# A change to a kernel

A Trainium2 kernel in Tile. Each change is traced through the code before it is run; then its result is given, and at the end why.

## The inputs

From the reference program:

~~~python
D_MODEL = 2048
BATCH = 1
SEQ = 256
DEPTH = 1
DEC_BATCH = 1
DEC_SEQ = 32
PAST_LEN = 128
CHUNK = 64
A_DK = 128
A_DV = 128
A_W = D_MODEL // 2
A_HEADS = A_W // A_DK
B_W = D_MODEL // 2
B_HEADDIM = 64
B_HEADS = B_W // B_HEADDIM
B_GROUPS = 2
B_DSTATE = 128
CONV_W = 4
B_CONV_DIM = B_W + 2 * B_GROUPS * B_DSTATE
C_W = D_MODEL // 2
C_GROUPS = 4
CMLP_CHUNK = 128
N_BRANCH = 3
D_FF = 4 * D_MODEL
IN_SIZES = (A_W, A_W, A_W, A_W, B_W, B_CONV_DIM, B_HEADS, C_W, C_W, N_BRANCH * D_MODEL)
IN_TOTAL = 4 * A_W + B_W + B_CONV_DIM + B_HEADS + 2 * C_W + N_BRANCH * D_MODEL
NORM_EPS = 1e-6
LB_FLOOR = 1e-30
kernel_name = 'hybrid_hgrn2_ssd_gmlp_stream_step'
~~~

The reference program's inputs, by name, type and shape:

~~~text
x_prompt: float32 [1, 256, 2048]
x_sample: float32 [1, 32, 2048]
state_hgrn: float32 [1, 1, 8, 128, 128]
state_ssm: float32 [1, 1, 16, 64, 128]
state_conv: float32 [1, 1, 3, 1536]
c_prompt: float32 [1, 2048]
c_sample: float32 [1, 2048]
norm1_g: float32 [1, 2048]
norm2_g: float32 [1, 2048]
w_mod: float32 [1, 2048, 12288]
b_mod: float32 [1, 12288]
w_in: float32 [1, 2048, 14864]
hgrn_lb: float32 [1, 1024]
hgrn_onorm_g: float32 [1, 1024]
ssm_conv_w: float32 [1, 4, 1536]
ssm_conv_b: float32 [1, 1536]
ssm_dt_bias: float32 [1, 16]
ssm_a_log: float32 [1, 16]
ssm_d: float32 [1, 16]
ssm_onorm_g: float32 [1, 1024]
cmlp_ln_g: float32 [1, 1024]
cmlp_ln_b: float32 [1, 1024]
cmlp_ws: float32 [1, 4, 128, 128]
cmlp_bs: float32 [1, 4, 128]
w_branch: float32 [1, 3072, 2048]
w_out: float32 [1, 2048, 2048]
w_up: float32 [1, 2048, 8192]
w_down: float32 [1, 8192, 2048]
final_g: float32 [2048]
~~~

## The kernel

This version passes the check below.

~~~python
from contextlib import ExitStack
from itertools import chain
import concourse.bass as bass
import concourse.tile as tile
from concourse import mybir
from concourse.masks import make_identity
from concourse._compat import with_exitstack
F32 = mybir.dt.float32
F32R = mybir.dt.float32r
U8 = mybir.dt.uint8
AF = mybir.ActivationFunctionType
ALU = mybir.AluOpType
PSUM = bass.MemoryType.PSUM
P = 128
D = 2048
NB = D // P
SEQ, DEC = 256, 32
T = SEQ + DEC
TX = T + 2
CH = ((0, 128), (128, 128), (256, 32))
SEGS = ((0, SEQ, 0), (SEQ, DEC, 1))
AH = 8
BH, BP, BG = 16, 64, 2
CVB = 12
DFF = 8192
EPS = 1e-6
LN2_50 = 34.657359027997264
COL_Q, COL_F, COL_I, COL_G = 0, 1024, 2048, 3072
COL_Z, COL_XBC, COL_DT = 4096, 5120, 6656
COL_U, COL_V, COL_GATE = 6672, 7696, 8720
@with_exitstack
def tile_step(ctx, tc, io, outs):
    nc = tc.nc
    V, S, G, TE = nc.vector, nc.scalar, nc.gpsimd, nc.tensor
    const = ctx.enter_context(tc.tile_pool(name="const", bufs=1))
    wpool = ctx.enter_context(tc.tile_pool(name="wpool", bufs=3))
    hpool = ctx.enter_context(tc.tile_pool(name="hpool", bufs=3 * NB))
    pmain = ctx.enter_context(tc.tile_pool(name="pmain", bufs=4, space=PSUM))
    paux = ctx.enter_context(tc.tile_pool(name="paux", bufs=2, space=PSUM))
    PRIO = 2500
    MTAG = ("raw", 5)
    MOD_PARTS = (2, 4, 3, 5)
    RA, RB, RC = 0.46, 0.46, 0.25
    MODR = 1.5
    RAW, WHI, WLO = 5, 3, 3
    EVB = 6
    EVP = 1500
    uid = [0]
    def nm(s):
        uid[0] += 1
        return f"{s}_{uid[0]}"
    def aux():
        return paux.tile([P, 512], F32, tag="aux", name=nm("aux"))
    mctx = ctx.enter_context(ExitStack())
    mconst = mctx.enter_context(tc.tile_pool(name="mconst", bufs=1))
    blk = mctx.enter_context(tc.tile_pool(name="blk", bufs=33))
    tmp = mctx.enter_context(tc.tile_pool(name="tmp", bufs=8))
    sml = mctx.enter_context(tc.tile_pool(name="sml", bufs=2))
    def bt(name, n=T):
        return blk.tile([P, n], F32, tag="blk", name=nm(name))
    def ht(name, dt=F32R):
        return hpool.tile([P, TX], dt, tag="h", name=nm(name))
    def tt(name, n=T):
        return tmp.tile([P, n], F32, tag="tmp", name=nm(name), padded_shape=[P, 296])
    def et(name):
        return tmp.tile([P, T], F32, tag="ev", name=nm(name), padded_shape=[P, 296], bufs=EVB)
    def t3(name):
        return blk.tile([P, 3, P], F32, tag="t3", name=nm(name), bufs=12)
    def t1(name):
        return sml.tile([P, P], F32, tag="t1", name=nm(name), bufs=6)
    ident = const.tile([P, P], F32, name="ident")
    make_identity(nc, ident)
    ones = const.tile([P, P], F32, name="ones")
    G.memset(ones, 1.0)
    eps_c = const.tile([P, 1], F32, name="eps_c")
    G.memset(eps_c, EPS)
    triu = const.tile([P, P], F32, name="triu")
    G.affine_select(out=triu, in_=ones, pattern=[[1, P]], compare_op=ALU.is_ge,
                    fill=0.0, base=0, channel_multiplier=-1)
    rst = const.tile([P, TX], F32, name="rst")
    G.memset(rst, 1.0)
    for c0, _ in CH:
        G.memset(rst[:, c0:c0 + 1], 0.0)
    selm = const.tile([P, 2], F32, name="selm")
    V.tensor_copy(out=selm, in_=ident[:, 0:2])
    for q in range(1, 4):
        V.tensor_add(out=selm, in0=selm, in1=ident[:, 32 * q:32 * q + 2])
    lv_masks = {}
    def level_mask(pool, L):
        m = t1("lvm")
        if L == 1:
            V.tensor_copy(out=m, in_=ident)
        else:
            h = L // 2
            n = P // L
            G.memset(m, 1.0)
            if n > 1:
                G.affine_select(out=m, in_=m, pattern=[[-L, n], [0, L]], compare_op=ALU.is_ge,
                                fill=0.0, base=0, channel_multiplier=1)
            G.affine_select(out=m, in_=m, pattern=[[L, n], [0, L]] if n > 1 else [[0, L]], compare_op=ALU.is_ge,
                            fill=0.0, base=h - 1, channel_multiplier=-1)
            G.affine_select(out=m, in_=m, pattern=[[0, n], [1, L]] if n > 1 else [[1, L]], compare_op=ALU.is_ge,
                            fill=0.0, base=-h, channel_multiplier=0)
        mu = pool.tile([P, P], U8, name=f"lvm{L}")
        V.tensor_copy(out=mu, in_=m)
        lv_masks[L] = mu
    crow = t1("crow")[0:32]
    with tc.high_priority(offset=2 * PRIO):
        nc.sync.dma_start(out=crow[0:16], in_=io["c_prompt"].rearrange("o (k p) -> (o k) p", p=P))
        nc.sync.dma_start(out=crow[16:32], in_=io["c_sample"].rearrange("o (k p) -> (o k) p", p=P))
    cT = const.tile([P, NB, 32], F32, name="cT")
    V.memset(cT, 0.0)
    with tc.high_priority(offset=2 * PRIO):
        ps = aux()
        TE.transpose(ps[:, 0:32], crow, ident[0:32, 0:32])
        S.activation(out=cT[:, :, 0:2].rearrange("p k s -> p s k"),
                     in_=ps[:, 0:32].rearrange("p (s k) -> p s k", s=2), func=AF.Silu)
    xrow = {}
    def load_x(engines, small):
        for i in range(6):
            w = min(3, NB - 3 * i) * P
            for c, (t0, n) in enumerate(CH[:2]):
                xrow[c, i] = t3("xt").rearrange("p a b -> p (a b)")[:, 0:w]
                engines[i // 3].dma_start(out=xrow[c, i], in_=io["x_prompt"][0, t0:t0 + n, i * 3 * P:i * 3 * P + w])
        for i in range(8):
            xrow[2, i] = small("xs", 2 * P)[0:DEC]
            G.dma_start(out=xrow[2, i], in_=io["x_sample"][0, :, i * 2 * P:(i + 1) * 2 * P])
    def transpose_x(j):
        ps = aux()
        for c, (t0, n) in enumerate(CH):
            i, k = divmod(j, 2 if c == 2 else 3)
            TE.transpose(ps[:, t0:t0 + n], xrow[c, i][:, k * P:(k + 1) * P], ident[0:n, 0:n])
        return ps
    with tc.high_priority(offset=2 * PRIO):
        load_x((S, nc.sync), bt)
    off = {}
    lists = ([("b_mod", 96), ("norm1_g", 16), ("norm2_g", 16)],
             [("hgrn_lb", 8), ("hgrn_onorm_g", 8), ("ssm_conv_w", 48), ("ssm_conv_b", 12), ("ssm_onorm_g", 8),
              ("cmlp_ln_g", 8), ("cmlp_ln_b", 8), ("final_g", 16)])
    pcols = []
    def load_params(i):
        tot = sum(n for _, n in lists[i])
        rows = t1("prow")[0:tot]
        r = 0
        for name, n in lists[i]:
            ap = io[name]
            if name == "ssm_conv_w":
                src = ap.rearrange("o j (k p) -> (o j k) p", p=P)
            elif name == "final_g":
                src = ap.rearrange("(k p) -> k p", p=P)
            else:
                src = ap.rearrange("o (k p) -> (o k) p", p=P)
            if i:
                G.dma_start(out=rows[r:r + n], in_=src)
            else:
                with tc.high_priority(offset=2 * PRIO):
                    nc.sync.dma_start(out=rows[r:r + n], in_=src)
            off[name] = (i, r)
            r += n
        cols = const.tile([P, tot], F32, name=f"pcol{i}")
        ps = aux()
        TE.transpose(ps[:, 0:tot], rows, ident[0:tot, 0:tot])
        V.tensor_copy(out=cols, in_=ps[:, 0:tot])
        pcols.append(cols)
    load_params(0)
    def par(name, j, n=1):
        i, r = off[name]
        return pcols[i][:, r + j:r + j + n]
    mod = const.tile([P, 6 * NB, 2], F32, name="mod")
    wm = io["w_mod"][0].rearrange("(k p) n -> p k n", p=P)
    def mod_stream(units):
        for u, (c0, w) in enumerate(units):
            ps = paux.tile([P, 512], F32, tag="modps", name=nm("modps"), bufs=2)
            nk = 1024 // w
            for q in range(NB // nk):
                with tc.high_priority(offset=PRIO):
                    raw = wpool.tile([P, nk, w], F32, tag="raw", name=nm("raw"), bufs=RAW)
                    nc.sync.dma_start(out=raw, in_=wm[:, nk * q:nk * (q + 1), c0:c0 + w])
                for i in range(nk):
                    k = nk * q + i
                    cg = k % 4
                    TE.matmul(ps[32 * cg:32 * cg + 32, 0:w], cT[:, k, :], raw[:, i, :],
                              start=k < 4, stop=k >= 12)
                if q == NB // nk - 1:
                    with tc.high_priority(offset=PRIO):
                        sb = wpool.tile([P, 512], F32, tag="modsb", name=nm("modsb"), bufs=1)
                        S.copy(out=sb[:, 0:w], in_=ps[:, 0:w])
                    mod_tail.append((c0 // P, w // P, ps, sb))
                if q == 1:
                    mod_flush()
                yield
        mod_flush()
    def mod_parts(parts):
        for part in parts:
            for half in range(2):
                ps = paux.tile([P, 512], F32, tag="modps", name=nm("modps"), bufs=2)
                c0 = part * D + half * 1024
                for k in range(NB):
                    with tc.high_priority(offset=PRIO):
                        raw = wpool.tile([P, 1024], F32, tag=MTAG[0], name=nm("mraw"), bufs=MTAG[1])
                        nc.sync.dma_start(out=raw, in_=wm[:, k, c0:c0 + 1024])
                    for cg in range(4):
                        TE.matmul(ps[32 * cg:32 * cg + 32, 0:256], cT[:, k, :], raw[:, cg * 256:(cg + 1) * 256],
                                  start=k == 0, stop=k == NB - 1)
                    if k == 1:
                        mod_flush()
                    yield
                with tc.high_priority(offset=PRIO):
                    sb = wpool.tile([P, 256], F32, tag="modsb", name=nm("modsb"), bufs=1)
                    S.copy(out=sb, in_=ps[:, 0:256])
                mod_tail.append((part * NB + half * 8, 0, ps, sb))
        mod_flush()
    mod_tail = []
    def mod_flush():
        while mod_tail:
            j, n, ps, sb = mod_tail.pop()
            if n:
                for b in range(n):
                    TE.matmul(ps[:, 2 * b:2 * b + 2], sb[:, b * P:(b + 1) * P], selm, start=True, stop=True)
                V.tensor_tensor(out=mod[:, j:j + n, :],
                                in0=ps[:, 0:2 * n].rearrange("p (b s) -> p b s", s=2),
                                in1=par("b_mod", j, n).unsqueeze(2).to_broadcast([P, n, 2]), op=ALU.add)
            else:
                for b in range(2):
                    TE.transpose(ps[:, b * P:(b + 1) * P], sb[:, b * P:(b + 1) * P], ident)
                v = ps[:, 0:2 * P].rearrange("p (b g r) -> p g b r", b=2, r=32)
                m = mod[:, j:j + 8, :].rearrange("p (g b) s -> p g b s", b=2)
                V.tensor_tensor(out=m, in0=v[:, :, :, 0:2], op=ALU.add,
                                in1=par("b_mod", j, 8).rearrange("p (g b) -> p g b", b=2).unsqueeze(3)
                                .to_broadcast([P, 4, 2, 2]))
    KG = ((0, 2), (2, 2), (4, 2), (6, 2), (8, 4), (12, 4))
    boot = [(part * D + k0 * P, nk * P) for k0, nk in KG for part in (0, 1)]
    mods = chain(mod_stream(boot), mod_parts(MOD_PARTS))
    mod_count = [0]
    def mod_steps(n):
        for _ in range(n):
            next(mods, None)
            mod_count[0] += 1
    def mod_drain(last):
        todo = 4 * NB + 2 * NB * (MOD_PARTS.index(last) + 1) + 2
        while mod_count[0] < todo:
            mod_steps(1)
    def product(w2d, col0, ncols, ahi, alo, evac, row0=0, n=T):
        evac2 = lambda j0, pts: [evac(j0 + b, p) for b, p in enumerate(pts)]
        nk = len(ahi)
        wv = w2d[row0:row0 + nk * P, :].rearrange("(k p) n -> p k n", p=P)
        for c0 in range(0, ncols, 256):
            product_group(wv, col0 + c0, nk, ahi, alo, evac2, c0 // P, n)
    ticks, mod_rate = [0.0], [RA]
    def product_part(wv, cols, k0, nk, ahi, alo, accs, first):
        with tc.high_priority(offset=PRIO):
            raw = wpool.tile([P, nk, 1024 // nk], F32, tag="raw", name=nm("raw"), bufs=RAW)
            for n, c in enumerate(cols):
                nc.sync.dma_start(out=raw[:, :, n * 256:(n + 1) * 256], in_=wv[:, k0:k0 + nk, c:c + 256])
            whi, wlo = halves(raw)
        pts = [pmain.tile([P, T], F32, tag="mm", name=nm("mm")) for _ in accs]
        for b, pt in enumerate(pts):
            cs = slice(b * P, (b + 1) * P)
            for i in range(nk):
                k = k0 + i
                TE.matmul(pt, whi[:, i, cs], alo[k], start=i == 0, stop=False)
                TE.matmul(pt, whi[:, i, cs], ahi[k], start=False, stop=False)
                TE.matmul(pt, wlo[:, i, cs], ahi[k], start=False, stop=i == nk - 1)
        with tc.high_priority(offset=EVP):
            for acc, pt in zip(accs, pts):
                if first:
                    S.copy(out=acc, in_=pt)
                else:
                    V.tensor_add(out=acc, in0=acc, in1=pt)
    def halves(raw):
        whi = wpool.tile(list(raw.shape), F32R, tag="whi", name=nm("whi"), bufs=WHI)
        wlo = wpool.tile(list(raw.shape), F32R, tag="wlo", name=nm("wlo"), bufs=WLO)
        S.copy(out=whi, in_=raw)
        V.tensor_sub(out=wlo, in0=raw, in1=whi)
        return whi, wlo
    def weights(wv, col, q):
        with tc.high_priority(offset=PRIO):
            raw = wpool.tile([P, 4, 256], F32, tag="raw", name=nm("raw"), bufs=RAW)
            nc.sync.dma_start(out=raw, in_=wv[:, q:q + 4, col:col + 256])
            return halves(raw)
    def product_group(wv, col, nk, ahi, alo, evac, j0, n=T):
        pts = [pmain.tile([P, n], F32, tag="mm", name=nm("mm")) for _ in range(2)]
        for q in range(0, nk, 4):
            whi, wlo = weights(wv, col, q)
            for b in range(2):
                cs = slice(b * P, (b + 1) * P)
                for i in range(4):
                    k = q + i
                    TE.matmul(pts[b], whi[:, i, cs], alo[k], start=k == 0, stop=False)
                    TE.matmul(pts[b], whi[:, i, cs], ahi[k], start=False, stop=False)
                    TE.matmul(pts[b], wlo[:, i, cs], ahi[k], start=False, stop=k == nk - 1)
            ticks[0] += mod_rate[0]
            mod_steps(int(ticks[0]))
            ticks[0] %= 1
        with tc.high_priority(offset=EVP):
            evac(j0, pts)
    rsb = bt("rsb")
    st = sml.tile([P, 3, 10], F32, tag="xst", name="xst", bufs=1)
    V.memset(st, 0.0)
    with tc.high_priority(offset=PRIO):
        for i in range(8):
            for c, src in ((c, xrow.get((c, i))) for c in range(3)):
                if src is not None:
                    n, w = src.shape
                    junk = aux()
                    S.activation(out=junk[0:n, 0:w], in_=src, func=AF.Square, accum_out=st[0:n, c, i:i + 1])
    mod_steps(8)
    V.tensor_reduce(out=st[:, :, 8], in_=st[:, :, 0:8], axis=mybir.AxisListType.X, op=ALU.add)
    S.activation(out=st[:, :, 9], in_=st[:, :, 8], func=AF.Sqrt, scale=1.0 / D, bias=eps_c)
    V.reciprocal(out=st[:, :, 8], in_=st[:, :, 9])
    ps = aux()
    for c, (t0, n) in enumerate(CH):
        TE.matmul(ps[:, t0:t0 + n], st[0:n, c, 8:9].to_broadcast([n, P]), ident[0:n, 0:n],
                  start=True, stop=True)
    V.tensor_copy(out=rsb[:, 0:T], in_=ps[:, 0:T])
    xn = {}
    def make_xn(k0, nk):
        for j in range(k0, k0 + nk):
            ps = transpose_x(j)
            xn[j] = ht("xn", F32)[:, 0:T]
            V.tensor_mul(out=xn[j], in0=ps[:, 0:T], in1=rsb[:, 0:T])
    s1 = const.tile([P, NB, 2], F32, name="s1")
    s2 = const.tile([P, NB, 2], F32, name="s2")
    def mod_scale(dst, name, part, j0, n):
        V.scalar_tensor_tensor(out=dst[:, j0:j0 + n, :], in0=mod[:, part * NB + j0:part * NB + j0 + n, :],
                               scalar=1.0, in1=par(name, j0, n).unsqueeze(2).to_broadcast([P, n, 2]),
                               op0=ALU.add, op1=ALU.mult)
    hhi, hlo = [], []
    def make_h(k0, nk):
        mod_flush()
        mod_scale(s1, "norm1_g", 1, k0, nk)
        for j in range(k0, k0 + nk):
            hf = tt("hf")
            for t0, n, s in SEGS:
                la = S.activation(out=hf[:, t0:t0 + n], in_=xn[j][:, t0:t0 + n], func=AF.Identity,
                             scale=s1[:, j, s:s + 1], bias=mod[:, j, s:s + 1])
            hi, lo = ht("hhi")[:, 0:T], ht("hlo")[:, 0:T]
            V.tensor_copy(out=hi, in_=hf)
            last = V.tensor_sub(out=lo, in0=hf, in1=hi)
            hhi.append(hi)
            hlo.append(lo)
        return last.ins, la.ins
    win = io["w_in"][0]
    wv_in = win.rearrange("(k p) n -> p k n", p=P)
    lbt = mconst.tile([P, 6, AH], F32, name="lbt")
    lb, lnlb, ln1m, om, cdf = (lbt[:, i] for i in range(5))
    def setup_a():
        for L in (128, 64, 32, 16, 8, 4, 2, 1):
            level_mask(const, L)
        tq = lbt[:, 5]
        V.tensor_sub(out=tq, in0=par("hgrn_lb", 0, AH), in1=par("hgrn_lb", 0, AH))
        S.activation(out=tq, in_=tq, func=AF.Exp)
        V.reciprocal(out=lb, in_=tq)
        V.tensor_mul(out=tq, in0=tq, in1=lb)
        V.tensor_sub(out=lb, in0=tq, in1=tq)
        V.tensor_scalar(out=tq, in0=lb, scalar1=1e-30, scalar2=float(2.0 ** 50), op0=ALU.max, op1=ALU.mult)
        S.activation(out=lnlb, in_=tq, func=AF.Ln)
        V.tensor_scalar_add(out=lnlb, in0=lnlb, scalar1=-LN2_50)
        V.tensor_scalar(out=om, in0=lb, scalar1=-1.0, scalar2=1.0, op0=ALU.mult, op1=ALU.add)
        S.activation(out=ln1m, in_=om, func=AF.Ln)
        V.tensor_sub(out=cdf, in0=ln1m, in1=lnlb)
    bA, kA, qA, gA, vA = {}, {}, {}, {}, {}
    def evac_f(h0, pts):
        hs = range(len(pts))
        az, l1, sp = ([et(x) for _ in pts] for x in ("az", "l1", "sp"))
        for i in hs:
            S.activation(out=az[i], in_=pts[i], func=AF.Abs)
        ld = tc.keep_in_program_order(S.preload_act_table_set("natural_log_exp_and_others"))
        with tc.issue_after(ld.ins):
            for i in hs:
                S.activation(out=az[i], in_=az[i], func=AF.Exp, scale=-1.0)
            for i in hs:
                S.activation(out=l1[i], in_=az[i], func=AF.Ln, bias=1.0)
                V.scalar_tensor_tensor(out=sp[i], in0=pts[i], scalar=0.0, in1=l1[i], op0=ALU.max, op1=ALU.add)
                V.scalar_tensor_tensor(out=l1[i], in0=pts[i], scalar=0.0, in1=l1[i], op0=ALU.min, op1=ALU.subtract)
            for i in hs:
                h, ls, dd = h0 + i, l1[i], az[i]
                S.activation(out=dd, in_=ls, func=AF.Abs, bias=cdf[:, h:h + 1])
                S.activation(out=dd, in_=dd, func=AF.Exp, scale=-1.0)
                S.activation(out=dd, in_=dd, func=AF.Ln, bias=1.0)
                kA[h] = bt("kA")
                S.activation(out=kA[h], in_=sp[i], func=AF.Exp, scale=-1.0, bias=ln1m[:, h:h + 1])
                V.tensor_scalar(out=ls, in0=ls, scalar1=ln1m[:, h:h + 1], scalar2=lnlb[:, h:h + 1],
                                op0=ALU.add, op1=ALU.max)
                V.tensor_add(out=ls, in0=ls, in1=dd)
                bA[h] = bt("bA")
                V.tensor_tensor_scan(out=bA[h], data0=rst[:, 0:T], data1=ls, initial=0.0, op0=ALU.mult, op1=ALU.add)
    def to_tokens(dst, src):
        pt = aux()
        for c, (t0, n) in enumerate(CH):
            TE.transpose(pt[0:n, c * P:(c + 1) * P], src[:, t0:t0 + n], ident)
        S.copy(out=dst[:, 0:2], in_=pt[:, 0:2 * P].rearrange("p (c f) -> p c f", c=2))
        V.tensor_copy(out=dst[0:DEC, 2], in_=pt[0:DEC, 2 * P:3 * P])
    def evac_i(h, ps):
        iv = et("iv")
        S.copy(out=iv, in_=ps)
        vA[h] = t3("vA")
        to_tokens(vA[h], iv)
    def evac_q(h, ps):
        qA[h] = bt("qA")
        S.activation(out=qA[h], in_=ps, func=AF.Silu)
    def evac_g(h, ps):
        gA[h] = bt("gA")
        S.activation(out=gA[h], in_=ps, func=AF.Silu)
    oA = {}
    def mixer_a(h):
        q, k, b = qA[h], kA[h], bA[h]
        att = tt("att")
        G.memset(att, 0.0)
        for L in (1, 2, 4, 8, 16, 32, 64, 128):
            W = T if L <= 32 else SEQ
            if L > 1:
                n, hf = W // L, L // 2
                v3 = lambda a: a[:, 0:W].rearrange("p (n l) -> p n l", l=L)
                br = v3(b)[:, :, hf - 1:hf].to_broadcast([P, n, hf])
                z = tt("z")
                zv = v3(z)
                V.tensor_tensor(out=zv[:, :, 0:hf], in0=br, in1=v3(b)[:, :, 0:hf], op=ALU.subtract)
                V.tensor_tensor(out=zv[:, :, hf:L], in0=v3(b)[:, :, hf:L], in1=br, op=ALU.subtract)
                S.activation(out=z[:, 0:W], in_=z[:, 0:W], func=AF.Exp)
                V.tensor_tensor(out=zv[:, :, 0:hf], in0=zv[:, :, 0:hf], in1=v3(k)[:, :, 0:hf], op=ALU.mult)
                V.tensor_tensor(out=zv[:, :, hf:L], in0=zv[:, :, hf:L], in1=v3(q)[:, :, hf:L], op=ALU.mult)
                zl, zr = z, z
            else:
                zl, zr = k, q
            pa = aux()
            for c, (t0, m) in enumerate(CH):
                if t0 < W:
                    TE.matmul(pa[0:m, t0:t0 + m], zl[:, t0:t0 + m], zr[:, t0:t0 + m], start=True, stop=True)
            mk = lv_masks[L]
            V.copy_predicated(out=att[:, 0:SEQ].rearrange("p (c t) -> p c t", t=P),
                              mask=mk.unsqueeze(1).to_broadcast([P, 2, P]),
                              data=pa[:, 0:SEQ].rearrange("p (c t) -> p c t", t=P))
            if W == T:
                V.copy_predicated(out=att[0:DEC, SEQ:T], mask=mk[0:DEC, 0:DEC], data=pa[0:DEC, SEQ:T])
        eb = tt("eb")
        S.activation(out=eb[:, 128:T], in_=b[:, 128:T], func=AF.Exp)
        qe = tt("qe")
        V.tensor_mul(out=qe[:, 128:T], in0=eb[:, 128:T], in1=q[:, 128:T])
        kd = tt("kd")
        for c, (t0, n) in enumerate(CH):
            S.activation(out=kd[:, t0:t0 + n], in_=b[:, t0:t0 + n], func=AF.Exp, scale=-1.0,
                         bias=b[:, t0 + n - 1:t0 + n])
        V.tensor_mul(out=kd, in0=kd, in1=k)
        kt = t3("kt")
        to_tokens(kt, kd)
        sA = t1("sA")
        G.dma_start(out=sA, in_=io["state_hgrn"][0, 0, h])
        pst = aux()
        for c, (t0, n) in enumerate(CH):
            TE.matmul(pst[:, c * P:(c + 1) * P], kt[0:n, c], vA[h][0:n, c], start=True, stop=True)
        st = [t1("stA") for _ in range(3)]
        V.tensor_copy(out=st[0], in_=pst[:, 0:P])
        V.scalar_tensor_tensor(out=st[1], in0=st[0], scalar=eb[:, 255:256], in1=pst[:, P:2 * P],
                               op0=ALU.mult, op1=ALU.add)
        V.scalar_tensor_tensor(out=st[2], in0=sA, scalar=eb[:, 287:288], in1=pst[:, 2 * P:3 * P],
                               op0=ALU.mult, op1=ALU.add)
        G.dma_start(out=outs[2][0, 0, h], in_=st[1])
        G.dma_start(out=outs[5][0, 0, h], in_=st[2])
        po = aux()
        for c, (t0, n) in enumerate(CH):
            TE.matmul(po[:, t0:t0 + n], vA[h][0:n, c], att[0:n, t0:t0 + n], start=True, stop=c == 0)
            if c:
                TE.matmul(po[:, t0:t0 + n], st[0] if c == 1 else sA, qe[:, t0:t0 + n], start=False, stop=True)
        sq = tt("sq")
        S.activation(out=sq, in_=po[:, 0:T], func=AF.Square)
        r = inv_rms(sq, 1.0 / P)
        oA[h] = q
        V.scalar_tensor_tensor(out=oA[h], in0=po[:, 0:T], scalar=par("hgrn_onorm_g", h), in1=r[:, 0:T],
                               op0=ALU.mult, op1=ALU.mult)
        V.tensor_mul(out=oA[h], in0=oA[h], in1=gA[h])
    def inv_rms(sq, scale):
        pq = aux()
        TE.matmul(pq[:, 0:T], ones, sq[:, 0:T], start=True, stop=True)
        r = tt("rms")
        S.activation(out=r[:, 0:T], in_=pq[:, 0:T], func=AF.Sqrt, scale=scale, bias=eps_c)
        V.reciprocal(out=r[:, 0:T], in_=r[:, 0:T])
        return r
    each = lambda ev: (lambda j0, pts: [ev(j0 + b, p) for b, p in enumerate(pts)])
    def split_y(ys):
        his, los = [], []
        for j in range(8):
            hi, lo = ht("yhi")[:, 0:T], ht("ylo")[:, 0:T]
            S.copy(out=hi, in_=ys[j])
            V.tensor_sub(out=lo, in0=ys[j], in1=hi)
            his.append(hi)
            los.append(lo)
        return his, los
    HX = T + 6
    xbc = {}
    cstT = mconst.tile([P, 36], F32, name="cstT")
    def setup_conv():
        cst = sml.tile([36, P], F32, tag="cst", name="cst", bufs=1)
        G.dma_start(out=cst, in_=io["state_conv"][0, 0].rearrange("t (k p) -> (t k) p", p=P))
        ps = aux()
        TE.transpose(ps[:, 0:36], cst, ident[0:36, 0:36])
        V.tensor_copy(out=cstT, in_=ps[:, 0:36])
    cnew = mconst.tile([P, 2, 3, CVB], F32, name="cnew")
    def evac_xbc(j, ps):
        xp = tmp.tile([P, HX], F32, tag="ev", name=nm("xp"), padded_shape=[P, 296], bufs=EVB)
        G.memset(xp[:, 0:3], 0.0)
        S.copy(out=xp[:, 3:3 + SEQ], in_=ps[:, 0:SEQ])
        G.tensor_copy(out=xp[:, 259:262], in_=cstT.rearrange("p (t k) -> p t k", k=CVB)[:, :, j])
        S.copy(out=xp[:, 262:HX], in_=ps[:, SEQ:T])
        G.tensor_copy(out=cnew[:, 0, :, j], in_=xp[:, 256:259])
        G.tensor_copy(out=cnew[:, 1, :, j], in_=xp[:, 291:294])
        cv = tmp.tile([P, 291], F32, tag="ev", name=nm("cv"), padded_shape=[P, 296], bufs=EVB)
        V.tensor_scalar(out=cv, in0=xp[:, 0:291], scalar1=par("ssm_conv_w", j), scalar2=par("ssm_conv_b", j),
                        op0=ALU.mult, op1=ALU.add)
        for i in range(1, 4):
            V.scalar_tensor_tensor(out=cv, in0=xp[:, i:i + 291], scalar=par("ssm_conv_w", i * CVB + j), in1=cv,
                                   op0=ALU.mult, op1=ALU.add)
        xbc[j] = bt("xbc")
        S.activation(out=xbc[j][:, 0:SEQ], in_=cv[:, 0:SEQ], func=AF.Silu)
        S.activation(out=xbc[j][:, SEQ:T], in_=cv[:, 259:291], func=AF.Silu)
    zB = {}
    def evac_z(j, ps):
        zB[j] = bt("zB")
        S.activation(out=zB[j], in_=ps, func=AF.Silu)
    def pair_rows(out, j, rows):
        for a in range(2):
            TE.matmul(out[a * BP:(a + 1) * BP], ident[0:BH, 2 * j + a:2 * j + a + 1].to_broadcast([BH, BP]), rows,
                      start=True, stop=True)
    dtc = mconst.tile([BH, 4], F32, name="dtc")
    dcol = mconst.tile([P, BH // 2], F32, name="dcol")
    def setup_dt():
        with nc.allow_non_contiguous_dma("16 values each"):
            G.dma_start(out=dtc[:, 0:1], in_=io["ssm_dt_bias"].rearrange("o h -> h o"))
            G.dma_start(out=dtc[:, 1:2], in_=io["ssm_a_log"].rearrange("o h -> h o"))
            G.dma_start(out=dtc[:, 2:3], in_=io["ssm_d"].rearrange("o h -> h o"))
        S.activation(out=dtc[:, 3:4], in_=dtc[:, 1:2], func=AF.Exp)
        V.tensor_scalar_mul(out=dtc[:, 3:4], in0=dtc[:, 3:4], scalar1=-1.0)
        ps = aux()
        for j in range(BH // 2):
            pair_rows(ps[:, j:j + 1], j, dtc[:, 2:3])
        V.tensor_copy(out=dcol, in_=ps[:, 0:BH // 2])
    dts = {}
    def do_dt():
        wdt = tmp.tile([P, NB, BH], F32, tag="tmp", name="wdt")
        with nc.allow_non_contiguous_dma("16 columns"):
            G.dma_start(out=wdt, in_=win[:, COL_DT:COL_DT + BH].rearrange("(k p) n -> p k n", p=P))
        wh = tmp.tile([P, NB, BH], F32R, tag="tmp", name="wdth")
        wl = tmp.tile([P, NB, BH], F32R, tag="tmp", name="wdtl")
        S.copy(out=wh, in_=wdt)
        V.tensor_sub(out=wl, in0=wdt, in1=wh)
        ps = aux()
        for k in range(NB):
            TE.matmul(ps[0:BH, 0:T], wh[:, k], hlo[k], start=k == 0, stop=False)
            TE.matmul(ps[0:BH, 0:T], wh[:, k], hhi[k], start=False, stop=False)
            TE.matmul(ps[0:BH, 0:T], wl[:, k], hhi[k], start=False, stop=k == NB - 1)
        z, l1, dt, dd = (tt(x)[0:BH, :] for x in ("zdt", "ldt", "dt", "ddt"))
        ac, ea = (mconst.tile([BH, T], F32, name=x) for x in ("acum", "eacum"))
        S.activation(out=z, in_=ps[0:BH, 0:T], func=AF.Identity, bias=dtc[:, 0:1])
        S.activation(out=l1, in_=z, func=AF.Abs)
        S.activation(out=l1, in_=l1, func=AF.Exp, scale=-1.0)
        S.activation(out=l1, in_=l1, func=AF.Ln, bias=1.0)
        V.scalar_tensor_tensor(out=dt, in0=z, scalar=0.0, in1=l1, op0=ALU.max, op1=ALU.add)
        V.tensor_scalar_mul(out=l1, in0=dt, scalar1=dtc[:, 3:4])
        V.tensor_tensor_scan(out=ac, data0=rst[0:BH, 0:T], data1=l1, initial=0.0, op0=ALU.mult, op1=ALU.add)
        for c, (t0, n) in enumerate(CH):
            S.activation(out=dd[:, t0:t0 + n], in_=ac[:, t0:t0 + n], func=AF.Exp, scale=-1.0,
                         bias=ac[:, t0 + n - 1:t0 + n])
        V.tensor_mul(out=dd, in0=dd, in1=dt)
        S.activation(out=ea[:, 128:T], in_=ac[:, 128:T], func=AF.Exp)
        pt = aux()
        for c, (t0, n) in enumerate(CH):
            for i, a in enumerate((dt, ac, dd)):
                o = (c * 3 + i) * BH
                TE.transpose(pt[0:n, o:o + BH], a[:, t0:t0 + n], ident[0:BH, 0:BH])
        tkm = mconst.tile([P, 3, 3, BH], F32, name="tkm")
        V.tensor_copy(out=tkm[:, 0:2], in_=pt[:, 0:6 * BH].rearrange("p (c i h) -> p c i h", c=2, i=3))
        V.tensor_copy(out=tkm[0:DEC, 2], in_=pt[0:DEC, 6 * BH:9 * BH].rearrange("p (i h) -> p i h", i=3))
        eal = mconst.tile([P, 2, BH], F32, name="eal")
        dg = mconst.tile([BH, 2, BH], F32, name="dg")
        for i, col in enumerate((255, 287)):
            V.tensor_scalar_mul(out=dg[:, i], in0=ident[0:BH, 0:BH], scalar1=ea[:, col:col + 1])
        pe = aux()
        TE.matmul(pe[:, 0:2 * BH], ones[0:BH, :], dg.rearrange("p i h -> p (i h)"), start=True, stop=True)
        V.tensor_copy(out=eal, in_=pe[:, 0:2 * BH].rearrange("p (i h) -> p i h", i=2))
        dts.update(ac=ac, ea=ea, tkm=tkm, eal=eal)
    ssB = {}
    cbB, btB = {}, {}
    def mixer_b_cb(g):
        Bf, Cf = xbc[8 + g], xbc[10 + g]
        pc = aux()
        for c, (t0, n) in enumerate(CH):
            TE.matmul(pc[0:n, t0:t0 + n], Bf[:, t0:t0 + n], Cf[:, t0:t0 + n], start=True, stop=True)
        cb = cbB[g] = bt("cb")
        V.tensor_tensor(out=cb[:, 0:SEQ].rearrange("p (c t) -> p c t", t=P),
                        in0=pc[:, 0:SEQ].rearrange("p (c t) -> p c t", t=P),
                        in1=triu.unsqueeze(1).to_broadcast([P, 2, P]), op=ALU.mult)
        V.tensor_tensor(out=cb[0:DEC, SEQ:T], in0=pc[0:DEC, SEQ:T], in1=triu[0:DEC, 0:DEC], op=ALU.mult)
        btB[g] = t3("btk")
        to_tokens(btB[g], Bf)
    def mixer_b(j):
        g = j // 4
        ac, ea, tkm, eal = (dts[n] for n in ("ac", "ea", "tkm", "eal"))
        Cf, cb, btk = xbc[10 + g], cbB[g], btB[g]
        ssm_rows = lambda ap: ap[0, 0].rearrange("(j a) p n -> j (a p) n", a=2)[j]
        sin = t1("sin")
        G.dma_start(out=sin, in_=ssm_rows(io["state_ssm"]))
        pi = aux()
        TE.transpose(pi[:, 0:P], sin, ident)
        snT = t1("snT")
        S.copy(out=snT, in_=pi[:, 0:P])
        px = aux()
        xdt, xdd, st = t3("xdt"), t3("xdd"), t3("stB")
        for c, (t0, n) in enumerate(CH):
            TE.transpose(px[0:n, c * P:(c + 1) * P], xbc[j][:, t0:t0 + n], ident)
        for i, dst in ((0, xdt), (2, xdd)):
            h2 = lambda a: a.rearrange("p c (h d) -> p c h d", d=BP)
            V.tensor_tensor(out=h2(dst[:, 0:2]), in0=h2(px[:, 0:256].rearrange("p (c f) -> p c f", c=2)),
                            in1=tkm[:, 0:2, i, 2 * j:2 * j + 2].unsqueeze(3).to_broadcast([P, 2, 2, BP]), op=ALU.mult)
            V.tensor_tensor(out=h2(dst[0:DEC, 2:3]), in0=h2(px[0:DEC, 256:384].rearrange("p (c f) -> p c f", c=1)),
                            in1=tkm[0:DEC, 2:3, i, 2 * j:2 * j + 2].unsqueeze(3).to_broadcast([DEC, 1, 2, BP]),
                            op=ALU.mult)
        pn = aux()
        for c, (t0, n) in enumerate(CH):
            TE.matmul(pn[:, c * P:(c + 1) * P], btk[0:n, c], xdd[0:n, c], start=True, stop=True)
        S.copy(out=st[:, 0], in_=pn[:, 0:P])
        for c in (1, 2):
            src = st[:, 0] if c == 1 else snT
            V.tensor_tensor(out=st[:, c].rearrange("p (h d) -> p h d", d=BP),
                            in0=src.rearrange("p (h d) -> p h d", d=BP),
                            in1=eal[:, c - 1, 2 * j:2 * j + 2].unsqueeze(2).to_broadcast([P, 2, BP]), op=ALU.mult)
        V.tensor_add(out=st[:, 1:3], in0=st[:, 1:3], in1=pn[:, P:3 * P].rearrange("p (c n) -> p c n", c=2))
        pf = aux()
        for i in range(2):
            TE.transpose(pf[:, i * P:(i + 1) * P], st[:, 1 + i], ident)
        so = [t1("so") for _ in range(2)]
        for i, o in ((0, 3), (1, 6)):
            S.copy(out=so[i], in_=pf[:, i * P:(i + 1) * P])
            G.dma_start(out=ssm_rows(outs[o]), in_=so[i])
        py = aux()
        for a in range(2):
            hh = 2 * j + a
            pa = aux()
            TE.matmul(pa[:, 0:T], ident[0:BH, hh:hh + 1].to_broadcast([BH, P]), ac, start=True, stop=True)
            m = tt("m")
            for c, (t0, n) in enumerate(CH):
                V.tensor_scalar(out=m[0:n, t0:t0 + n], in0=pa[0:n, t0:t0 + n],
                                scalar1=tkm[0:n, c, 1, hh:hh + 1], scalar2=0.0, op0=ALU.subtract, op1=ALU.min)
            for n, t0, w in ((P, 0, SEQ), (DEC, SEQ, DEC)):
                S.activation(out=m[0:n, t0:t0 + w], in_=m[0:n, t0:t0 + w], func=AF.Exp)
                V.tensor_mul(out=m[0:n, t0:t0 + w], in0=m[0:n, t0:t0 + w], in1=cb[0:n, t0:t0 + w])
            for c, (t0, n) in enumerate(CH):
                TE.matmul(py[a * BP:(a + 1) * BP, t0:t0 + n], xdt[0:n, c, a * BP:(a + 1) * BP], m[0:n, t0:t0 + n],
                          start=True, stop=True)
        po = aux()
        TE.matmul(po[:, 0:P], st[:, 0], Cf[:, 128:256], start=True, stop=True)
        TE.matmul(po[:, P:160], snT, Cf[:, 256:T], start=True, stop=True)
        pair_rows(po[:, 160:320], j, ea[:, 128:T])
        e2 = tt("e2")
        S.copy(out=e2[:, 0:160], in_=po[:, 160:320])
        V.tensor_mul(out=e2[:, 0:160], in0=e2[:, 0:160], in1=po[:, 0:160])
        y = xbc[j]
        V.scalar_tensor_tensor(out=y, in0=y, scalar=dcol[:, j:j + 1], in1=py[:, 0:T], op0=ALU.mult, op1=ALU.add)
        V.tensor_add(out=y[:, 128:T], in0=y[:, 128:T], in1=e2[:, 0:160])
        V.tensor_mul(out=y, in0=y, in1=zB[j])
        sq = tt("sq")
        S.activation(out=sq, in_=y, func=AF.Square)
        if j % 4 == 0:
            ssB[g] = bt("ssB")
            G.tensor_copy(out=ssB[g], in_=sq[:, 0:T])
        else:
            G.tensor_add(out=ssB[g], in0=ssB[g], in1=sq[:, 0:T])
        if j % 4 == 3:
            r = inv_rms(ssB[g], 1.0 / 512)
            for i in range(4 * g, 4 * g + 4):
                V.scalar_tensor_tensor(out=xbc[i], in0=xbc[i], scalar=par("ssm_onorm_g", i), in1=r[:, 0:T],
                                       op0=ALU.mult, op1=ALU.mult)
    merged, mhi, mlo = {}, {}, {}
    G0 = 8
    sg0 = {}
    def evac_gate0(j, ps):
        sg0[j] = ps
        S.activation(out=sg0[j], in_=ps, func=AF.Sigmoid)
    def branch(kk, first, y, last=False):
        yhi, ylo = split_y(y)
        wv_b = io["w_branch"][0][kk * 1024:(kk + 1) * 1024, :].rearrange("(k p) n -> p k n", p=P)
        sg = sg0 if first else {}
        def evac_gate(j, ps):
            sg[j] = et("sg")
            S.activation(out=sg[j], in_=ps, func=AF.Sigmoid)
        def evac_y(j, ps):
            if first:
                merged[j] = sg[j] if j < G0 else bt("mrg")
                V.tensor_mul(out=merged[j], in0=sg[j], in1=ps)
            else:
                V.tensor_mul(out=sg[j], in0=sg[j], in1=ps)
                V.tensor_add(out=merged[j], in0=merged[j], in1=sg[j])
                if last:
                    mhi[j] = blk.tile([P, T], F32R, tag="blk", name=nm("mhi"))
                    S.copy(out=mhi[j], in_=merged[j])
                    mlo[j] = blk.tile([P, T], F32R, tag="blk", name=nm("mlo"))
                    V.tensor_sub(out=mlo[j], in0=merged[j], in1=mhi[j])
        for j0 in range(0, NB, 2):
            if j0 not in sg:
                product_group(wv_in, COL_GATE + kk * D + j0 * P, NB, hhi, hlo, each(evac_gate), j0)
            product_group(wv_b, j0 * P, 8, yhi, ylo, each(evac_y), j0)
            yield
    def steps(gen, n):
        for _ in range(n):
            next(gen, None)
    wsT = mconst.tile([P, 4, P], F32, name="wsT")
    bsb = mconst.tile([P, 4, P], F32, name="bsb")
    def setup_c():
        wsr = [t1("wsr") for _ in range(4)]
        for g in range(4):
            G.dma_start(out=wsr[g], in_=io["cmlp_ws"][0, g])
        ps = aux()
        for g in range(4):
            TE.transpose(ps[:, g * P:(g + 1) * P], wsr[g], ident)
        V.tensor_copy(out=wsT, in_=ps.rearrange("p (g t) -> p g t", t=P))
        G.affine_select(out=wsT, in_=wsT, pattern=[[0, 4], [1, P]], compare_op=ALU.is_ge, fill=0.0,
                        base=0, channel_multiplier=-1)
        G.dma_start(out=bsb, in_=io["cmlp_bs"][0].partition_broadcast(P))
    vC, uC = {}, {}
    mean = {}
    def evac_v(j, ps):
        vC[j] = ps
        S.activation(out=vC[j], in_=ps, func=AF.Gelu)
        if j == 0:
            mean["s"] = bt("sumC")
            G.tensor_copy(out=mean["s"], in_=vC[j])
        else:
            G.tensor_add(out=mean["s"], in0=mean["s"], in1=vC[j])
    def evac_u(j, ps):
        uC[j] = ps
        S.activation(out=uC[j], in_=ps, func=AF.Gelu)
    def mixer_c():
        pm = aux()
        TE.matmul(pm[:, 0:T], ones, mean["s"], start=True, stop=True)
        mu = bt("mu")
        S.activation(out=mu, in_=pm[:, 0:T], func=AF.Copy, scale=1.0 / 1024)
        ss = bt("ssC")
        for j in range(8):
            V.tensor_sub(out=vC[j], in0=vC[j], in1=mu)
            sq = ss if j == 0 else tt("sq")
            S.activation(out=sq[:, 0:T], in_=vC[j], func=AF.Square)
            if j:
                G.tensor_add(out=ss, in0=ss, in1=sq[:, 0:T])
        rs = inv_rms(ss, 1.0 / 1024)
        vt = []
        for j in range(8):
            V.tensor_mul(out=vC[j], in0=vC[j], in1=rs[:, 0:T])
            V.tensor_scalar(out=vC[j], in0=vC[j], scalar1=par("cmlp_ln_g", j), scalar2=par("cmlp_ln_b", j),
                            op0=ALU.mult, op1=ALU.add)
            vt.append(t3("vtC"))
            to_tokens(vt[j], vC[j])
            G.dma_start(out=outs[8][0, 0, :, j * P:(j + 1) * P], in_=vt[j][0:DEC, 2])
        return vt
    def finish_c(j, vt):
        g = j // 2
        pm = aux()
        for c, (t0, n) in enumerate(CH):
            TE.matmul(pm[:, t0:t0 + n], vt[j][0:n, c], wsT[0:n, g, 0:n], start=True, stop=True)
        y = tt("yC")
        V.tensor_tensor(out=y[:, 0:SEQ].rearrange("p (c t) -> p c t", t=P),
                        in0=pm[:, 0:SEQ].rearrange("p (c t) -> p c t", t=P),
                        in1=bsb[:, g:g + 1, :].to_broadcast([P, 2, P]), op=ALU.add)
        V.tensor_add(out=y[:, SEQ:T], in0=pm[:, SEQ:T], in1=bsb[:, g, 0:DEC])
        V.tensor_mul(out=uC[j], in0=uC[j], in1=y)
    part = ([(COL_V, j, each(evac_v)) for j in range(0, 8, 2)] + [(COL_U, j, each(evac_u)) for j in range(0, 8, 2)]
            + [(COL_XBC, j, each(evac_xbc)) for j in range(8, CVB, 2)]
            + [(COL_GATE + 2 * D, j, each(evac_gate0)) for j in range(0, G0, 2)])
    accs = [[bt("acc") for _ in range(2)] for _ in part]
    make_xn(*KG[0])
    last = make_h(*KG[0])
    make_xn(*KG[1])
    need = [sum(2 * NB * n // 8 for _, n in KG[:i + 1]) for i in range(len(KG))]
    done, made, e = need[0], 1, 0.0
    for g, (k0, nk) in enumerate(KG):
        if g == 3:
            with tc.issue_after(last[0]), tc.issue_after(last[1]):
                load_params(1)
                setup_conv()
                setup_c()
                setup_dt()
                setup_a()
        m = 4 // nk
        for n in range(0, len(part), m):
            e += MODR if done < need[-1] + 2 else RA
            while e >= 1 or (n == 0 and made <= g and done < need[made]):
                mod_steps(1)
                done += 1
                e -= 1
            while made < len(KG) and (done >= need[made] + 2 or n == 0 and made <= g):
                last = make_h(*KG[made])
                made += 1
                if made < len(KG):
                    make_xn(*KG[made])
            es = part[n:n + m]
            product_part(wv_in, [c0 + j * P for c0, j, _ in es], k0, nk, hhi, hlo,
                         [a for acc in accs[n:n + m] for a in acc], g == 0)
            if g == len(KG) - 1:
                with tc.high_priority(offset=EVP):
                    for (c0, j, ev), acc in zip(es, accs[n:n + m]):
                        ev(j, acc)
    do_dt()
    vt = mixer_c()
    for j in range(8):
        finish_c(j, vt)
    mixer_b_cb(0)
    mixer_b_cb(1)
    bC = branch(2, True, uC)
    for h in range(0, AH, 2):
        product_group(wv_in, COL_F + h * P, NB, hhi, hlo, evac_f, h)
        product_group(wv_in, COL_I + h * P, NB, hhi, hlo, each(evac_i), h)
        product_group(wv_in, COL_Q + h * P, NB, hhi, hlo, each(evac_q), h)
        product_group(wv_in, COL_G + h * P, NB, hhi, hlo, each(evac_g), h)
        mixer_a(h)
        mixer_a(h + 1)
        steps(bC, 2)
    bA_ = None
    mod_rate[0] = RB
    for j in range(0, 8, 2):
        product_group(wv_in, COL_XBC + j * P, NB, hhi, hlo, each(evac_xbc), j)
        product_group(wv_in, COL_Z + j * P, NB, hhi, hlo, each(evac_z), j)
        mixer_b(j)
        mixer_b(j + 1)
        if bA_ is None:
            bA_ = branch(0, False, oA)
        steps(bA_, 2)
    ps = aux()
    TE.transpose(ps[0:72, 0:P], cnew.rearrange("p s t k -> p (s t k)"), ident)
    cno = sml.tile([72, P], F32, tag="cno", name="cno", bufs=1)
    V.tensor_copy(out=cno, in_=ps[0:72, 0:P])
    G.dma_start(out=outs[4][0, 0].rearrange("t (k p) -> (t k) p", p=P), in_=cno[0:36])
    G.dma_start(out=outs[7][0, 0].rearrange("t (k p) -> (t k) p", p=P), in_=cno[36:72])
    load_x((nc.sync, nc.sync), tt)
    steps(branch(1, False, xbc, True), 8)
    mod_drain(3)
    x1, h2hi, h2lo = [], [], []
    mod_scale(s2, "norm2_g", 4, 0, NB)
    def evac_out(j, ps):
        hi, lo = ht("h2hi"), ht("h2lo")
        for t0, n, s in SEGS:
            V.scalar_tensor_tensor(out=x1[j][:, t0:t0 + n], in0=ps[:, t0:t0 + n],
                                   scalar=mod[:, 2 * NB + j, s:s + 1], in1=x1[j][:, t0:t0 + n],
                                   op0=ALU.mult, op1=ALU.add)
        for t0, n, s in SEGS:
            S.activation(out=hi[:, t0:t0 + n], in_=x1[j][:, t0:t0 + n], func=AF.Copy, scale=s2[:, j, s:s + 1])
        for t0, n, s in SEGS:
            V.scalar_tensor_tensor(out=lo[:, t0:t0 + n], in0=x1[j][:, t0:t0 + n], scalar=s2[:, j, s:s + 1],
                                   in1=hi[:, t0:t0 + n], op0=ALU.mult, op1=ALU.subtract)
        V.tensor_copy(out=hi[:, T:TX], in_=mod[:, 3 * NB + j])
        V.tensor_sub(out=lo[:, T:TX], in0=mod[:, 3 * NB + j], in1=hi[:, T:TX])
        h2hi.append(hi)
        h2lo.append(lo)
        if j == 0:
            S.activation(out=rst[:, 0:T], in_=x1[j], func=AF.Square)
        else:
            sq = et("sq")
            S.activation(out=sq, in_=x1[j], func=AF.Square)
            (V if j > NB - 4 else G).tensor_add(out=rst[:, 0:T], in0=rst[:, 0:T], in1=sq)
    wv_out = io["w_out"][0].rearrange("(k p) n -> p k n", p=P)
    for j in range(0, NB, 2):
        for i in (j, j + 1):
            x1.append(ht("x1", F32)[:, 0:T])
            S.copy(out=x1[i], in_=transpose_x(i)[:, 0:T])
        product_group(wv_out, j * P, NB, mhi, mlo, each(evac_out), j)
    mod_rate[0] = RC
    mctx.close()
    npool = ctx.enter_context(tc.tile_pool(name="npool", bufs=4))
    def nt(name):
        return npool.tile([P, T], F32, tag="nt", name=nm(name), padded_shape=[P, TX], bufs=8)
    def x_tile(name):
        return npool.tile([P, T], F32, tag="x", name=nm(name), bufs=NB)
    def rms2():
        ps = aux()
        TE.matmul(ps[:, 0:T], ones, rst[:, 0:T], start=True, stop=True)
        S.activation(out=rst[:, 0:T], in_=ps[:, 0:T], func=AF.Sqrt, scale=1.0 / D, bias=eps_c)
        V.reciprocal(out=rst[:, 0:T], in_=rst[:, 0:T])
    wup, wdn = io["w_up"][0], io["w_down"][0]
    NS = DFF // D
    yacc = {}
    fin, turned = {}, {}
    stage = [npool.tile([P, 3, 512], F32, name=f"stage{q}", bufs=1) for q in range(4)]
    def final(j):
        sq = nt("sqf")
        S.activation(out=sq, in_=x1[j], func=AF.Square)
        if j == 0 or j >= NB - 2:
            fin[j] = sq
        else:
            (V if j > NB - 6 else G).tensor_add(out=fin[0], in0=fin[0], in1=sq)
        V.tensor_scalar_mul(out=x1[j], in0=x1[j], scalar1=par("final_g", j))
    def turn(j):
        pt = turned[j] = aux()
        for c, (t0, n) in enumerate(CH):
            TE.transpose(pt[0:n, c * P:(c + 1) * P], x1[j][:, t0:t0 + n], ident)
        if j < NB - 2:
            st = stage[j // 4][:, :, (j % 4) * P:(j % 4 + 1) * P]
            S.copy(out=st[:, 0:2], in_=pt[:, 0:SEQ].rearrange("p (c f) -> p c f", c=2))
            V.tensor_copy(out=st[0:DEC, 2], in_=pt[0:DEC, SEQ:3 * P])
    for sl in range(NS):
        uhi, ulo = {}, {}
        def evac_up(j, ps):
            if sl == 0 and j == 0:
                rms2()
            r = npool.tile([P, TX], F32, tag="nt", name=nm("r"), bufs=8)
            V.tensor_mul(out=r, in0=ps, in1=rst)
            for t0, n, s in SEGS:
                S.activation(out=r[:, t0:t0 + n], in_=r[:, t0:t0 + n], func=AF.Relu, bias=r[:, T + s:T + s + 1])
            r = r[:, 0:T]
            V.tensor_mul(out=r, in0=r, in1=r)
            uhi[j] = npool.tile([P, T], F32R, tag="u", name=nm("uhi"), bufs=36)
            ulo[j] = npool.tile([P, T], F32R, tag="u", name=nm("ulo"), bufs=36)
            S.copy(out=uhi[j], in_=r)
            V.tensor_sub(out=ulo[j], in0=r, in1=uhi[j])
        def evac_dn(j, ps):
            if sl == 0:
                yacc[j] = x_tile("yacc")
                V.tensor_copy(out=yacc[j], in_=ps)
                return
            y = ps
            if sl < NS - 1:
                y = yacc[j]
                V.tensor_add(out=y, in0=y, in1=ps)
            if sl >= NS - 2:
                for t0, n, s in SEGS:
                    V.scalar_tensor_tensor(out=x1[j][:, t0:t0 + n], in0=y[:, t0:t0 + n],
                                           scalar=mod[:, 5 * NB + j, s:s + 1], in1=x1[j][:, t0:t0 + n],
                                           op0=ALU.mult, op1=ALU.add)
            if sl == NS - 1:
                final(j)
                if j % 2 and j > 2:
                    turn(j - 3)
                    turn(j - 2)
        product(wup, sl * D, D, h2hi, h2lo, evac_up, n=TX)
        product(wdn, 0, D, [uhi[j] for j in range(NB)], [ulo[j] for j in range(NB)], evac_dn, row0=sl * D)
    pr = paux.tile([P, 512], F32, tag="modps", name="pr", bufs=2)
    parts = [0, NB - 2, NB - 1]
    for c, (t0, n) in enumerate(CH):
        for j in parts:
            TE.matmul(pr[0:n, c:c + 1], fin[j][:, t0:t0 + n], ones[:, 0:1], start=j == 0, stop=j == NB - 1)
    turn(NB - 2)
    turn(NB - 1)
    rc = npool.tile([P, 3], F32, name="rc", bufs=1)
    V.memset(rc, 1.0)
    S.activation(out=rc[:, 0:2], in_=pr[:, 0:2], func=AF.Sqrt, scale=1.0 / D, bias=eps_c)
    S.activation(out=rc[0:DEC, 2:3], in_=pr[0:DEC, 2:3], func=AF.Sqrt, scale=1.0 / D, bias=eps_c[0:DEC])
    V.reciprocal(out=rc, in_=rc)
    for q in range(4):
        for c, (t0, n) in enumerate(CH):
            w = 2 * P if q == 3 else 4 * P
            todo = [(stage[q][0:n, c, 0:w], stage[q][0:n, c, 0:w])]
            if q == 3:
                todo += [(stage[q][0:n, c, (j % 4) * P:(j % 4 + 1) * P], turned[j][0:n, c * P:(c + 1) * P])
                         for j in parts[1:]]
            for i, (o, x) in enumerate(todo):
                if c == 1 or i == 1:
                    S.activation(out=o, in_=x, func=AF.Copy, scale=rc[0:n, c:c + 1])
                else:
                    V.tensor_scalar_mul(out=o, in0=x, scalar1=rc[0:n, c:c + 1])
        fs = slice(q * 512, (q + 1) * 512)
        nc.sync.dma_start(out=outs[0][0, :, fs].rearrange("(c p) f -> p c f", p=P), in_=stage[q][:, 0:2])
        nc.sync.dma_start(out=outs[1][0, :, fs], in_=stage[q][0:DEC, 2])
_INS = ["x_prompt", "x_sample", "state_hgrn", "state_ssm", "state_conv", "c_prompt", "c_sample",
        "norm1_g", "norm2_g", "w_mod", "b_mod", "w_in", "hgrn_lb", "hgrn_onorm_g", "ssm_conv_w",
        "ssm_conv_b", "ssm_dt_bias", "ssm_a_log", "ssm_d", "ssm_onorm_g", "cmlp_ln_g", "cmlp_ln_b",
        "cmlp_ws", "cmlp_bs", "w_branch", "w_out", "w_up", "w_down", "final_g"]
_OUTS = [(1, 256, 2048), (1, 32, 2048), (1, 1, 8, 128, 128), (1, 1, 16, 64, 128), (1, 1, 3, 1536),
         (1, 1, 8, 128, 128), (1, 1, 16, 64, 128), (1, 1, 3, 1536), (1, 1, 32, 1024)]
def kernel(**inputs):
    import numpy as _np
    import concourse.bacc as _bacc
    import concourse.tile as _tile
    from concourse import mybir as _mybir
    from concourse.bass_utils import run_bass_kernel_spmd as _run
    nc = _bacc.Bacc("TRN2", target_bir_lowering=False, num_devices=1)
    arrays, io, outs = {}, {}, []
    for name in _INS:
        a = _np.ascontiguousarray(inputs[name])
        arrays[f"in_{name}_dram"] = a
        io[name] = nc.dram_tensor(f"in_{name}_dram", a.shape, _mybir.dt.from_np(a.dtype), kind="ExternalInput").ap()
    for i, shape in enumerate(_OUTS):
        outs.append(nc.dram_tensor(f"out_{i}_dram", shape, _mybir.dt.float32, kind="ExternalOutput").ap())
    with _tile.TileContext(nc) as tc:
        tile_step(tc, io, outs)
    r = _run(nc, [arrays], core_ids=[0])
    return tuple(r.results[0][f"out_{i}_dram"] for i in range(len(_OUTS)))
~~~

## The check

Each version is built for the chip and then run in the instruction-level simulator with its race detector on. The run must end, and the outputs must be finite and agree with the reference within bounds. A version can fail by a data race, a semaphore race, a deadlock, NaN or inf, wrong values, a read of memory that it has not written, or a refusal by the build. The simulator fills memory that was never written with NaN and refuses most reads of bytes that still belong to an earlier tile. Tile gives a tile its slot at its first write; tiles of one tag take their slots in the order in which the code first writes them, while other ready work may be reordered; a deadlock over slots is found when the kernel is built. The race detector takes semaphore waits and drains, with what follows from them, as order. Queue order serves between TensorE's matmuls and transposes, except in the row-tile case below; on another engine it does not order a compute instruction's write after an earlier compute instruction's read, whatever the distance. It also counts as data races, when nothing orders them, two engines on one PSUM bank and 32-partition quadrant, reads included; two matmuls from different row tiles of one tiling mode into one bank and quadrant; and two Pool instructions in which different Q7 cores both read or both write the same 16 partitions, the cores being counted from each operand's start partition. A wait on an engine's compute instruction covers its earlier compute instructions. Most reads of SBUF or PSUM bytes last written under another tensor's name are refused, padding included.

## Change 1, to the kernel above

~~~diff
--- before.py
+++ after.py
@@ -53,7 +53,7 @@
         return paux.tile([P, 512], F32, tag="aux", name=nm("aux"))
     mctx = ctx.enter_context(ExitStack())
     mconst = mctx.enter_context(tc.tile_pool(name="mconst", bufs=1))
-    blk = mctx.enter_context(tc.tile_pool(name="blk", bufs=33))
+    blk = mctx.enter_context(tc.tile_pool(name="blk", bufs=31))
     tmp = mctx.enter_context(tc.tile_pool(name="tmp", bufs=8))
     sml = mctx.enter_context(tc.tile_pool(name="sml", bufs=2))
     def bt(name, n=T):
~~~

### Trace

1. The diff has one hunk: `blk = mctx.enter_context(tc.tile_pool(name="blk", bufs=33))` becomes `bufs=31`. It alters the slot count of tag "blk" in pool blk (`bt` tiles, plus the `mhi` and `mlo` tiles that name the tag directly). Tag "t3" sets its own `bufs=12`. No PSUM bank, shape, semaphore or index changes.

2. Space: two slots fewer of 288 fp32 columns each, so SBUF use falls. This closes at once.

3. Does the first phase still find slots? `load_x((S, nc.sync), bt)` writes 8 `xs`, `rsb` makes 9, and `accs` holds 14 pairs, 28 tiles, all first written in g=0. `need` is [8,16,24,32,48,64]. With MODR 1.5, `done` runs 9, 11, 12, 14, 15, 17, 18 over the seven trips of g=0, so `make_xn(*KG[2])` precedes the seventh part and xs 0 to 2 are released. Live demand is then 5+1+28 = 34, above 31 and also above 33.

4. Does that excess hang? With 31 slots, accs 26 to 28 wait, and their sources hold three of the four "mm" tiles. The fourth keeps rotating through g=1, since the other accs already exist. At n=8 of g=1 `done` is 26, so `make_xn(*KG[3])` frees xs 3 and acc 26 is written. Accs 27 and 28 need xs 4 and 5, read by `make_xn(*KG[4])`, which comes at n=6 of g=2 (`done` 35). Until then the g=1 sources for accs 27 and 28 fill "mm". The parts at n=0, 2 and 4 of g=2 can fill the three `whi` and `wlo` slots, while mod matmuls use `raw` and "modps", neither exhausted. `make_xn` needs only aux and "h". The transposes run, xs 4 and 5 are freed, and the phase continues.

5. Middle phases. After the last part: vC 8, uC 8, xbc 4, sg0 8, sumC 1 = 29; `mixer_c` with `mu` and `ssC` reaches 30 after sumC is read. In the head loop, h=0 starts from uC 8, C 2, cb 2, sg0 8 = 20 and adds kA, bA, qA, gA pairs: 28. At h=6 the live set is oA 6, merged 12, C 2, cb 2 = 22, plus 8 = 30. All fit 31.

6. B loop, j=0: oA 8, merged 16, C 2, cb 2 = 28, plus xbc 2 and zB 2 = 32. Here zB[1] waits one slot. `V.tensor_mul(out=y, in0=y, in1=zB[j])` in `mixer_b(0)` needs only zB[0], and its release supplies zB[1]. `ssB[0]` then waits for zB[1], read in `mixer_b(1)` without needing ssB. That resolves, and `split_y` in `branch(0, False, oA)` frees 8 more.

7. Last B trips: at j=6, merged 16, xbc 6, C 1, cb 1, ssB 1 = 25, plus 4 = 29. Afterwards merged 16 and xbc 8 remain. `branch(1, False, xbc, True)` begins with `split_y`, which copies xbc into "h" tiles and leaves merged 16 alone.

8. Does the `last=True` path fit? For each j, `mhi[j] = blk.tile([P, T], F32R, tag="blk", ...)` and `mlo[j] = blk.tile(...)` take two slots, and `merged[j]` is released only after `V.tensor_sub(out=mlo[j], in0=merged[j], in1=mhi[j])`. After j=0 the count is 15+2 = 17, and after j=7 it is 8+16 = 24. After j=13 it is 2+28 = 30. At j=14, mhi[14] takes slot 31. mlo[14] then needs a 32nd slot; merged[14] cannot leave before mlo[14] is written, and merged[15] waits for later tiles of the same tag. The old count agrees: the peak at j=15 is 1+16+16 = 33, exactly the former bufs.

9. Could an earlier mhi or mlo be freed first? Their readers are the matmuls of `product_group(wv_out, j * P, NB, mhi, mlo, ...)`. All eight groups read every k from 0 to 15, and each group finishes only after `alo[15]` and `ahi[15]`. The "mm" tag has four tiles, two per group, so the later groups cannot open accumulation until earlier ones are evacuated, which needs mlo[14]. So mhi[0] stays held by the last group. Even without merged, the finished set is 16+16 = 32 tiles, more than 31. No reordering escapes this.

10. Weighing: the early excesses in steps 4 and 6 drain through other releases. The excess in step 8 has no release that does not depend on the blocked write, on any schedule. The forecast is a slot deadlock found while the kernel is built, before any numbers exist.

Verdict before the run: it deadlocks (chance of passing: 2 in 100).

### Result

The version deadlocked.

~~~text
DeadlockException: Deadlock detected!
Tile mlo_2260_13428 (needed by I-13429, InstTensorTensor from kernel.py::696) is waiting for a slot of tag 'blk' of pool 'blk' (bufs=31); all of that tag's slots are held by mhi_2039_11897, mhi_2041_11903, mhi_2070_12115, mhi_2072_12121, mhi_2103_12339, mhi_2105_12345, mhi_2133_12551, mhi_2135_12557, mhi_2164_12769, mhi_2166_12775, mhi_2195_12987, mhi_2197_12993, mhi_2226_13205, mhi_2228_13211, mhi_2259_13426, mlo_2040_11899, mlo_2042_11905, mlo_2071_12117, mlo_2073_12123, mlo_2104_12341, mlo_2106_12347, mlo_2134_12553, mlo_2136_12559, mlo_2165_12771, mlo_2167_12777, mlo_2196_12989, mlo_2198_1 [cut]
Tile whi_2324_13828 (needed by I-13830, InstTensorCopy from kernel.py::273) is waiting for a slot of tag 'whi' of pool 'wpool' (bufs=3); all of that tag's slots are held by whi_2280_13552, whi_2305_13722, whi_2320_13792.
Tile aux_2314_13777 (needed by I-13778, InstMatmult from kernel.py::132) is waiting for a slot of tag 'aux' of pool 'paux' (bufs=2); all of that tag's slots are held by aux_2288_13605, aux_2290_13611.
Tile mm_2317_13788 (needed by I-13796, InstMatmult from kernel.py::289) is waiting for a slot of tag 'mm' of pool 'pmain' (bufs=4); all of that tag's slots are held by mm_2267_13449, mm_2268_13450, mm_2291_13616, mm_2292_13617.
Tile raw_2352_14028 (needed by I-14029, InstDMACopy from kernel.py::279) is waiting for a slot of tag 'raw' of pool 'wpool' (bufs=5); all of that tag's slots are held by raw_2323_13826, raw_2326_13856, raw_2330_13892, raw_2345_13962, raw_2349_13998.
If the tiles on a line above must be live at the same time, raise bufs= for their tag or give some of them another tag.
  line 979, in kernel: with _tile.TileContext(nc) as tc:
~~~

## Trying a fix

Step 8 found it: `mlo_2260`, likely mlo[14], waits for a 32nd slot of tag "blk" (`bufs=31`) behind 15 `mhi` tiles and the `mlo` tiles, whose list is cut. A repair that keeps `bufs=31` can house one finished pair elsewhere; tag "h" has free slots once the last gate group has read `hhi` and `hlo`.

~~~diff
--- before.py
+++ after.py
@@ -691,7 +691,7 @@
                 V.tensor_add(out=merged[j], in0=merged[j], in1=sg[j])
                 if last:
-                    mhi[j] = blk.tile([P, T], F32R, tag="blk", name=nm("mhi"))
+                    mhi[j] = ht("mhi")[:, 0:T] if j == NB - 2 else blk.tile([P, T], F32R, tag="blk", name=nm("mhi"))
                     S.copy(out=mhi[j], in_=merged[j])
-                    mlo[j] = blk.tile([P, T], F32R, tag="blk", name=nm("mlo"))
+                    mlo[j] = ht("mlo")[:, 0:T] if j == NB - 2 else blk.tile([P, T], F32R, tag="blk", name=nm("mlo"))
                     V.tensor_sub(out=mlo[j], in0=merged[j], in1=mhi[j])
         for j0 in range(0, NB, 2):
~~~

Tag "blk" now peaks at 3+26+2 = 31 at j=13, 30 at j=14 and 1+28+2 = 31 at j=15. The risk moves to "h", 48 slots: in the last `w_out` group 16 `x1`, 28 `h2` tiles and the pair make 46. Two more writes fill it, and the last two wait only for matmuls already free to run. Space does not grow. A pass is expected, with no slack left in "blk". Chance of passing: 91 in 100.

The patched version passed the check.

The run confirms that index 14's pair in tag "h" closes the deadlock and that no later fault follows in the simulator; the patched version was not run on a chip. It cures the fault and keeps `bufs=31`, so the two saved slots stay saved. It adds an order: tag "h" now has the index 14 pair first written before `x1[0]`. Tag "blk" still peaks at 31 of 31.

## Why change 1 failed

The rule comes from the slot allocator: a blocked first write is a deadlock when no holder of its tag can finish without that write. Here `merged[14]` has its last read in the blocked subtraction, and the whole `mhi` and `mlo` set is needed by every `w_out` group. Before the change, `bufs=33` equalled the peak at j=15, with no slot to spare.

On a chip. The build stops while the instructions are being ordered, so no program exists and nothing reaches a chip.

The trace in hindsight. The forecast was right, and by the real cause. Steps 8 and 9 decided it, and both hold: one counts up to the blocked write, the other rules out an earlier release. The early excesses of steps 4 and 6 do drain: the patched version keeps `bufs=31`, leaves those phases as they were, and passes.

To carry over. When a pool's `bufs` is lowered, count the live tiles of that tag through every phase, above all where a loop writes two tiles for each one it releases and a later stage needs the whole set. Compare each phase's peak, here 33 in the last branch, with the new count, and ask whether any release can come before the blocked write.
